# A change to a kernel

A Trainium2 kernel in Tile for eight cores. Each change is traced through the code before it is run; then its result is given, and at the end why.

## The reference

~~~python
import jax, jax.numpy as jnp
from jax import lax
import numpy as np
D_MODEL = 1024
BATCH = 1
SEQ = 512
DEPTH = 2
CHUNK = 64
D_MIX = D_MODEL
GM_WIDTH = D_MIX // 2
GM_HEADS = 8
GM_HEAD_DIM = GM_WIDTH // GM_HEADS
GM_BLOCK = 128
SB_WIDTH = D_MIX - GM_WIDTH
SB_HEADS = 8
SB_HEAD_DIM = SB_WIDTH // SB_HEADS
SB_BLOCK = 128
IN_COLS = 2 * GM_WIDTH + 3 * SB_WIDTH
PEER_HEADS = 8
PEER_QUERY_DIM = 256
PEER_HALF = PEER_QUERY_DIM // 2
N_KEYS = 128
N_EXPERTS = N_KEYS * N_KEYS
PEER_TOPK = 16
PEER_BLOCK = 128
ADA_SCALE = 0.5
EPS = 1e-6
kernel_name = "hybrid_gmlp_stickbreaking_peer_adaln"
def rmsnorm(x, g):
    xf = x.astype(jnp.float32)
    y = xf * lax.rsqrt(jnp.mean(xf * xf, axis=-1, keepdims=True) + EPS)
    return (y * g.astype(jnp.float32)).astype(x.dtype)
def spatial_gating(u, v, ws, bs, v_gain):
    B, S, _ = v.shape
    pos_chunk = jnp.arange(GM_BLOCK) // CHUNK
    mask = pos_chunk[None, :] <= pos_chunk[:, None]
    w = jnp.where(mask[None], ws, jnp.zeros_like(ws))
    vh = v.reshape(B, S // GM_BLOCK, GM_BLOCK, GM_HEADS, GM_HEAD_DIM)
    vh = rmsnorm(vh, v_gain.reshape(GM_HEADS, GM_HEAD_DIM))
    z = jnp.einsum('hts,bnshc->bnthc', w, vh) + bs.T[None, None, :, :, None]
    return u * z.reshape(B, S, GM_WIDTH)
def stick_breaking(q, k, v):
    B, S, H, dh = q.shape
    scale = 1.0 / np.sqrt(dh)
    outs = []
    for i in range(S // SB_BLOCK):
        t0, t1 = i * SB_BLOCK, (i + 1) * SB_BLOCK
        qb, kb, vb = q[:, t0:t1], k[:, :t1], v[:, :t1]
        z = jnp.einsum('bthd,bshd->bhts', qb, kb).astype(jnp.float32) * scale
        t_idx = t0 + jnp.arange(SB_BLOCK)[:, None]
        s_idx = jnp.arange(t1)[None, :]
        causal = s_idx < t_idx
        log_beta = jax.nn.log_sigmoid(z)
        log_keep = jnp.where(causal, jax.nn.log_sigmoid(-z), 0.0)
        later = lax.cumsum(log_keep, axis=3, reverse=True) - log_keep
        a = jnp.where(causal, jnp.exp(log_beta + later), 0.0)
        outs.append(jnp.einsum('bhts,bshd->bthd', a.astype(vb.dtype), vb))
    return jnp.concatenate(outs, axis=1)
def mixer(h, w_in, gm_ws, gm_bs, gm_vnorm, out_norm_a, out_norm_b, w_out):
    B, S, _ = h.shape
    proj = h @ w_in
    a_u, a_v, sq, sk, sv = jnp.split(
        proj, [GM_WIDTH, 2 * GM_WIDTH, 2 * GM_WIDTH + SB_WIDTH, 2 * GM_WIDTH + 2 * SB_WIDTH], axis=-1)
    y_a = spatial_gating(jax.nn.gelu(a_u), jax.nn.gelu(a_v), gm_ws, gm_bs, gm_vnorm)
    hs = (B, S, SB_HEADS, SB_HEAD_DIM)
    y_b = stick_breaking(sq.reshape(hs), sk.reshape(hs), sv.reshape(hs)).reshape(B, S, SB_WIDTH)
    y = jnp.concatenate([rmsnorm(y_a, out_norm_a), rmsnorm(y_b, out_norm_b)], axis=-1)
    return y @ w_out
def peer_ffn(h, wq, k1, k2, u_tab, v_tab):
    B, S, D = h.shape
    hb = h.reshape((B * S) // PEER_BLOCK, PEER_BLOCK, D)
    def block(xb):
        q = (xb @ wq).reshape(PEER_BLOCK, PEER_HEADS, 2, PEER_HALF)
        s1 = jnp.einsum('phd,kd->phk', q[:, :, 0], k1).astype(jnp.float32)
        s2 = jnp.einsum('phd,kd->phk', q[:, :, 1], k2).astype(jnp.float32)
        v1, i1 = lax.top_k(s1, PEER_TOPK)
        v2, i2 = lax.top_k(s2, PEER_TOPK)
        cand = (v1[..., :, None] + v2[..., None, :]).reshape(PEER_BLOCK, PEER_HEADS, PEER_TOPK * PEER_TOPK)
        cand_id = (i1[..., :, None] * N_KEYS + i2[..., None, :]).reshape(PEER_BLOCK, PEER_HEADS, PEER_TOPK * PEER_TOPK)
        top_s, top_pos = lax.top_k(cand, PEER_TOPK)
        eid = jnp.take_along_axis(cand_id, top_pos, axis=-1)
        g = jax.nn.softmax(top_s, axis=-1)
        ue = u_tab[eid]
        ve = v_tab[eid]
        act = jax.nn.gelu(jnp.einsum('pd,phkd->phk', xb, ue))
        return jnp.einsum('phk,phkd->pd', g.astype(xb.dtype) * act, ve)
    return lax.map(block, hb).reshape(B, S, D)
def setup_float32(seed: int = 0) -> dict:
    key = jax.random.key(0)
    ks = jax.random.split(key, 20)
    f32 = jnp.float32
    nrm = lambda k, shape, s: jax.random.normal(k, shape, f32) * s
    L, D = DEPTH, D_MODEL
    return {
        "x": nrm(ks[0], (BATCH, SEQ, D), 1.0),
        "c": nrm(ks[1], (BATCH, D), 1.0),
        "ada_w": nrm(ks[2], (L, D, 6 * D), ADA_SCALE * D ** -0.5),
        "ada_b": nrm(ks[3], (L, 6 * D), 0.02),
        "norm_mix": 1.0 + nrm(ks[4], (L, D), 0.05),
        "norm_ffn": 1.0 + nrm(ks[5], (L, D), 0.05),
        "w_in": nrm(ks[6], (L, D, IN_COLS), D ** -0.5),
        "gm_ws": nrm(ks[7], (L, GM_HEADS, GM_BLOCK, GM_BLOCK), GM_BLOCK ** -0.5),
        "gm_bs": 1.0 + nrm(ks[8], (L, GM_HEADS, GM_BLOCK), 0.1),
        "gm_vnorm": 1.0 + nrm(ks[9], (L, GM_WIDTH), 0.05),
        "out_norm_a": 1.0 + nrm(ks[10], (L, GM_WIDTH), 0.05),
        "out_norm_b": 1.0 + nrm(ks[11], (L, SB_WIDTH), 0.05),
        "w_out": nrm(ks[12], (L, D_MIX, D), D_MIX ** -0.5),
        "peer_wq": nrm(ks[13], (L, D, PEER_HEADS * PEER_QUERY_DIM), D ** -0.5),
        "peer_k1": nrm(ks[14], (L, N_KEYS, PEER_HALF), PEER_HALF ** -0.5),
        "peer_k2": nrm(ks[15], (L, N_KEYS, PEER_HALF), PEER_HALF ** -0.5),
        "peer_u": nrm(ks[16], (L, N_EXPERTS, D), D ** -0.5),
        "peer_v": nrm(ks[17], (L, N_EXPERTS, D), PEER_HEADS ** -0.5),
        "final_norm": 1.0 + nrm(ks[18], (D,), 0.05),
    }
def reference_float32(x, c, ada_w, ada_b, norm_mix, norm_ffn, w_in, gm_ws, gm_bs, gm_vnorm,
              out_norm_a, out_norm_b, w_out, peer_wq, peer_k1, peer_k2, peer_u, peer_v,
              final_norm):
    c_act = jax.nn.silu(c)
    for l in range(DEPTH):
        mod = c_act @ ada_w[l] + ada_b[l]
        sh1, sc1, g1, sh2, sc2, g2 = jnp.split(mod[:, None, :], 6, axis=-1)
        h = rmsnorm(x, norm_mix[l]) * (1.0 + sc1) + sh1
        x = x + g1 * mixer(h, w_in[l], gm_ws[l], gm_bs[l], gm_vnorm[l],
                           out_norm_a[l], out_norm_b[l], w_out[l])
        h = rmsnorm(x, norm_ffn[l]) * (1.0 + sc2) + sh2
        x = x + g2 * peer_ffn(h, peer_wq[l], peer_k1[l], peer_k2[l], peer_u[l], peer_v[l])
    return rmsnorm(x, final_norm)
_drawn_inputs = setup_float32
def setup_float32(seed=0):
    import zlib
    import numpy as np
    out = dict(_drawn_inputs(seed))
    spreads = {}
    factors = {'norm_ffn': 2.988, 'gm_vnorm': 4.664, 'out_norm_a': 3.31, 'out_norm_b': 3.27}
    for name, (base, spread) in spreads.items():
        noise = np.random.default_rng([zlib.crc32(name.encode()), seed]).standard_normal(out[name].shape)
        drawn = base * np.exp(spread * noise) if base else spread * noise
        out[name] = __import__('jax').numpy.asarray(drawn.astype(out[name].dtype))
    for name, factor in factors.items():
        out[name] = (out[name] * factor).astype(out[name].dtype)
    return out
def setup_inputs():
    return {k: jnp.asarray(v).astype(jnp.bfloat16) for k, v in setup_float32(0).items()}
def reference(**inputs):
    out = reference_float32(**{k: v.astype(jnp.float32) for k, v in inputs.items()})
    return jax.tree.map(lambda v: v.astype(jnp.bfloat16), out)
~~~

## The kernel

This version passes the check below. Parts that the changes do not touch are left out, as marked.

~~~python
import heapq
import itertools
import concourse.bass as bass
from concourse import mybir
f32, bf, i32, u16 = mybir.dt.float32, mybir.dt.bfloat16, mybir.dt.int32, mybir.dt.uint16
AF = mybir.ActivationFunctionType
ALU = mybir.AluOpType
AX = mybir.AxisListType
W8 = ("core_a", "core_b", "hbm")
# ... lines 10 to 16 stand in the diff
        "ada_b": (None, W8),
        "gm_ws": (None, W8, None, None),
        "gm_bs": (None, W8, None),
# ... lines 20 to 24 left out
class Plan:
    LAT = 0.16
    def __init__(self, res):
        self.now, self.seq = 0.0, itertools.count()
        self.time, self.free_at, self.ready = [], {}, []
        self.res, self.blocked, self.events, self.waiters = dict(res), {}, set(), {}
    def spawn(self, gen, prio, at=None, pending=None):
        heapq.heappush(self.time, (self.now if at is None else at, next(self.seq), gen, prio, pending))
    def set(self, ev):
        self.events.add(ev)
        for gen, prio in self.waiters.pop(ev, []):
            self.spawn(gen, prio)
    def step(self, gen, prio, pending):
        while True:
# ... lines 39 to 57 left out
            elif cmd == "put":
                if self.blocked.get(arg):
                    p, _, g = heapq.heappop(self.blocked[arg])
# ... lines 61 to 63 left out
            elif cmd == "ev" and arg not in self.events:
                self.waiters.setdefault(arg, []).append((gen, prio))
                return
    def run(self):
        while self.time or self.ready:
            granted = True
            while granted:
                granted = False
                self.ready.sort(key=lambda r: r[:2])
# ... lines 73 to 79 stand in the diff
                        self.grant(gen, prio, eng, cost)
                        granted = True
                        break
# ... lines 83 to 85 left out
            t, _, gen, prio, pending = heapq.heappop(self.time)
            self.now = max(self.now, t)
            if gen is not None:
                self.step(gen, prio, pending)
        assert not self.waiters and not any(self.blocked.values()), (self.waiters, self.blocked)
    def grant(self, gen, prio, eng, cost):
        try:
            nxt = gen.send(eng)
        except StopIteration:
            return
        self.spawn(gen, prio, self.now + cost + self.LAT, nxt)
def V(c):
    return "op", {"V": c}
def A(c):
# ... lines 100 to 105 stand in the diff
    return "get", t
def PUT(t):
    return "put", t
def WAIT(d):
    return "wait", d
def EV(e):
    return "ev", e
def kernel(tc, ins, outs):
    nc = tc.nc
    out = outs[0]
    vec, act, pe, pool_e, sync = nc.vector, nc.scalar, nc.tensor, nc.gpsimd, nc.sync
# ... lines 117 to 123 stand in the diff
         tc.psum_pool(name="psum", bufs=1) as pp:
        def psum(shape, dt, tag, name):
            return pp.tile(shape, dt, tag=tag, bufs={"pu": 2, "pv": 2, "pm": 4}[tag], name=name)
        def pm(shape, dt=f32, name="pm"):
            return psum(shape, dt, "pm", name)
        warm = cp.tile([128, 1], f32, name="warm")
        vec.memset(warm[:], 0.0)
        act.activation(warm[:], warm[:], AF.Gelu_apprx_tanh)
        vrow = cp.tile([128, 128], bf, name="vrow")
        vec.memset(vrow[:], 0.0)
        act.dma_start(out=vrow[0:8, :], in_=ins["c"].rearrange("o (k p) -> (o k) p", p=128))
        act.dma_start(out=vrow[8:20, :], in_=ins["ada_b"].rearrange("l (i p) -> (l i) p", p=128))
# ... lines 136 to 145 stand in the diff
        xsrc = ins["x"][0].rearrange("(j c i) d -> c j i d", j=4, c=8)
        def load_x():
            sync.dma_start(out=xin, in_=xsrc[bass.ds(pid, 1), :, :, :])
        onesf = cp.tile([128, 128], f32, name="onesf")
        vec.memset(onesf[:], 1.0)
        identf = cp.tile([128, 128], f32, name="identf")
        pool_e.affine_select(out=identf[:], in_=onesf[:], pattern=[[-1, 128]], compare_op=ALU.is_equal,
                             fill=0.0, base=0, channel_multiplier=1)
        ident = cp.tile([128, 128], bf, name="ident")
# ... lines 155 to 164 stand in the diff
        vec.memset(zer[:], 0.0)
# ... lines 166 to 171 stand in the diff
        vec.tensor_reduce(out=self32[:], in_=identf[:].rearrange("p (r i) -> p i r", i=16), axis=AX.X, op=ALU.add)
        sel = cp.tile([128, 16], bf, name="sel")
        vec.tensor_copy(sel[:], self32[:])
        issued = []
        def load(nbytes, emit, eff=1.0):
            yield GET("DMA")
            ins_ = emit()
            if ins_ is not None:
                issued.append(ins_.ins)
                if len(issued) > DEPTH:
                    tc.add_manual_dep(issued[-1], issued[-1 - DEPTH].name,
                                      mybir.DependencyInfo(mybir.DependencyClass.Sync, mybir.DependencyReason.DATA),
                                      reason="short DMA queues")
            yield WAIT(nbytes / 330e3 * eff + 0.05)
            yield PUT("DMA")
        adaw, w_in, w_out, wq, kT, wsT, vg = ({} for _ in range(7))
        uT, vt = {}, {}
        def load_ada(l):
            src = ins["ada_w"][l].rearrange("(k p) c -> p k c", p=128)
            for h in range(4):
                def emit(h=h):
                    a = wp.tile([128, 2, 1024], bf, tag=f"vt{4 * l + h}", bufs=1, name=f"adaw{l}_{h}")
                    adaw[l, h] = a
                    return sync.dma_start(out=a[:, :, 0:768], in_=src[:, 2 * h:2 * h + 2, :])
                yield from load(128 * 2 * 768 * 2, emit)
            plan.spawn(modulation(l), (0 if l == 0 else 500), plan.now + 2.0)
        def load_in(l):
            w = wp.tile([128, 8, 320], bf, tag="w_in", bufs=2, name=f"w_in{l}")
            src = ins["w_in"][l].rearrange("(k p) (g h c) -> g p k h c", p=128, g=5, h=8)
# ... lines 201 to 211 left out
        def ws_transpose(l, wsr):
            yield GET("pm")
            yield P(0.07)
# ... lines 215 to 217 left out
            t = wp.tile([128, 128], bf, tag="wsT", bufs=2, name=f"wsT{l}")
            vec.tensor_copy(t[:], p[:])
            vec.memset(t[64:128, 0:64], 0.0)
            wsT[l] = t
# ... lines 222 to 233 stand in the diff
        def load_keys(l):
            def emit():
                wq[l] = wp.tile([128, 8, 256], bf, tag="wq", bufs=1, name=f"wq{l}")
                return sync.dma_start(out=wq[l][:], in_=ins["peer_wq"][l].rearrange("(k p) c -> p k c", p=128))
            yield from load(128 * 4096, emit)
# ... lines 239 to 256 left out
        def load_u(l, prio):
            src = ins["peer_u"][l].rearrange("(e p) d -> p e d", p=128)
            for e2 in range(8):
                yield GET("un")
                box = []
                def emit():
                    un = wk.tile([128, 2, 1024], bf, tag="un", bufs=2, name=f"un{l}_{e2}")
                    box.append(un)
                    return sync.dma_start(out=un[:], in_=src[:, 2 * e2:2 * e2 + 2, :])
                yield from load(128 * 4096, emit)
                plan.spawn(u_transpose(l, e2, box[0], prio), prio, plan.now + 2.0)
# ... lines 268 to 274 stand in the diff
                for kk in range(2):
                    yield P(0.27)
                    if p is None:
                        p = psum([128, 8, 128], bf, "pu", "up")
# ... lines 279 to 285 stand in the diff
                plan.set(("uT", l, e))
            yield PUT("un")
        def load_v(l):
            src = ins["peer_v"][l].rearrange("(e p) d -> p e d", p=128)
            for e2 in range(8):
                if l > 0:
                    yield EV(("v_free", l - 1, e2))
                else:
                    yield EV(("ada", 0 if e2 < 4 else 1))
                def emit():
                    t = wp.tile([128, 2, 1024], bf, tag=f"vt{e2}", bufs=1, name=f"vt{l}_{e2}")
                    vt[l, e2] = t
# ... lines 298 to 303 stand in the diff
        def exchange(dst, src, stream, **pat):
            with tc.collective(replica_groups=GROUPS, shared_outs=[dst], sems=1, stream=stream) as cc:
# ... lines 306 to 312 stand in the diff
        def vectors():
            yield WAIT(3.0)
            yield GET("pm")
            yield P(0.07)
            pvv = pm([128, 64], bf, "pvv")
            pe.transpose(pvv[:], vrow[0:64, :], ident[0:64, 0:64])
            yield V(0.2)
            vec.tensor_copy(vcol[:, 0:36], pvv[:, 0:36])
# ... lines 321 to 326 left out
            vec.scalar_tensor_tensor(sil[:], th[:], 1.0, vcol[:, 0:8], ALU.add, ALU.mult)
            yield V(0.08)
            vec.tensor_scalar(cact[:], sil[:], 0.5, None, ALU.mult)
            yield WAIT(0.0)
            plan.set("vec")
        def vectors2():
            yield WAIT(2.0)
            yield GET("pm")
            yield P(0.07)
# ... lines 336 to 342 stand in the diff
            yield WAIT(2.0)
            yield GET("pm")
            yield P(0.3)
# ... lines 346 to 348 left out
            for j in range(NT):
# ... lines 350 to 354 left out
        def modulation(l):
# ... lines 356 to 382 left out
            a2 = cp.tile([128, 8], f32, name=f"a2_{l}")
            vec.scalar_tensor_tensor(a2[:], mm[:, 32:40], 1.0, vcol[:, 36 + 8 * l:44 + 8 * l], ALU.add, ALU.mult)
            mods[l].update(b2=mm[:, 24:32], a2=a2[:], g2=mm[:, 40:48])
            yield WAIT(0.0)
            plan.set(("mod2", l))
        def bc_k(ap, n):
            return ap.unsqueeze(1).to_broadcast([ap.shape[0], n, ap.shape[1]])
# ... lines 390 to 436 stand in the diff
            h = wk.tile([128, 8, 16], bf, tag="h", bufs=3, name=f"h_{nm}")
            yield V(0.2)
            if b is None:
                vec.tensor_mul(h[:], h1[:], bc_in(a, 16))
            else:
                h2 = wk.tile([128, 8, 16], f32, tag="h2", bufs=3, name=f"h2_{nm}")
                vec.tensor_mul(h2[:], h1[:], bc_in(a, 16))
                yield V(0.2)
                vec.tensor_add(h[:], h2[:], bc_in(b, 16))
            yield GET("e" + tag)
            e = wk.tile([128, 8, 8, 16], bf, tag="e" + tag, bufs={"m": 2, "f": 3}[tag], name=f"e_{nm}")
            exchange(e[:], h[:], "ag" + tag, repeat="R p k i -> S p R k i")
            yield WAIT(2.7)
            yield PUT("norm")
# ... lines 451 to 457 stand in the diff
        def stick(l, j, e, y, done):
            nm = f"{l}_{j}"
# ... lines 460 to 462 left out
            yield GET("pm")
            yield P(0.55)
# ... lines 465 to 488 left out
            eng = yield X(0.07 + 0.067 * n, 0.1 + 0.107 * n)
# ... lines 490 to 512 left out
            for b in range(n):
                yield EV(("sv", l, b))
            yield GET("pm")
            yield P(0.035 * n)
            pyb = pm([128, 64], f32, "pyb")
            for b in range(n):
                pe.matmul(pyb[:], lhsT=aT[:, 128 * b:128 * b + 128], rhs=sv_s[l, b][:], start=(b == 0), stop=(b == j))
            eng = yield X(0.13, 0.1)
# ... lines 521 to 526 stand in the diff
            m = mods.get(l, dict(a1=None, b1=None))
            e = yield from norm_ag(l, j, m["a1"], m["b1"], "m")
            m = mods[l]
# ... lines 530 to 535 stand in the diff
            eng = yield X(0.34, 0.95)
            en = wk.tile([128, 8, 128], bf, tag="en", bufs=1, name=f"en{nm}")
            (vec.tensor_copy if eng == "V" else act.copy)(
                en[:].rearrange("p k (r i) -> p k r i", i=16), e[:].rearrange("p r k i -> p k r i"))
            yield GET("pm")
            yield P(0.8)
# ... lines 542 to 546 left out
            guv = wk.tile([128, 128], f32, tag="guv", bufs=2, name=f"guv{nm}")
# ... lines 548 to 555 left out
            junk = wk.tile([128, 64], f32, tag="junk", bufs=2, name=f"junk{nm}")
            ssv = wk.tile([128, 1], f32, tag="ssv", bufs=2, name=f"ssv{nm}")
            act.activation(junk[:], guv[:, 64:128], AF.Square, accum_out=ssv[:])
            rv = yield from rsqrt(ssv[:], 64, [128, 1], "v" + nm, "v")
            yield V(0.2)
            vh = wk.tile([128, 64], bf, tag="vh", bufs=2, name=f"vh{nm}")
            vec.scalar_tensor_tensor(vh[:], guv[:, 64:128], rv, vg[l][:], ALU.mult, ALU.mult)
            yield GET("pm")
            yield P(0.04)
# ... lines 565 to 573 stand in the diff
            py = pm([128, 128], bf, "py")
# ... lines 575 to 607 stand in the diff
            yield GET("pm")
            pq = None
            for h in range(2):
                yield P(0.54)
                if pq is None:
# ... lines 613 to 615 left out
                              start=(k == 0), stop=(k == 7))
            yield A(0.27)
# ... lines 618 to 625 stand in the diff
            psc = pm([128, 2, 128], f32, "psc")
            for h in range(2):
                pe.matmul(psc[:, h, :], lhsT=qs[:, h, :], rhs=kT[l][:, h, :], start=True, stop=True)
            yield A(0.27)
            s = wk.tile([128, 2, 128], f32, tag="s", bufs=2, name=f"s{nm}")
            act.copy(s[:], psc[:])
# ... lines 632 to 672 left out
            ab = wk.tile([128, 2, 16], u16, tag="ab", bufs=2, name=f"ab{nm}")
# ... lines 674 to 701 left out
            yield WAIT(1.9)
            yield PUT("topk")
            yield GET("gs")
            yield V(0.1)
            prf = wk.tile([128, 3, 16], f32, tag="prf", bufs=2, name=f"prf{nm}")
            vec.tensor_copy(prf[:], prr[:])
            gs = wk.tile([128, 8, 16, 16], bf, tag="gs", bufs=1, name=f"gs{nm}")
            done = []
# ... lines 710 to 721 stand in the diff
            gr = wk.tile([128, 8, 16, 16], bf, tag="gr", bufs=2, name=f"gr{nm}")
            exchange(gr[:], gs[:], "g", rearrange="R p S e i -> S p R e i")
            yield WAIT(3.2)
            yield PUT("gs")
            return gr
        def softmax(l, j, dd, trip):
            nm = f"{l}_{j}"
            yield A(0.11)
# ... lines 730 to 740 left out
            vec.scalar_tensor_tensor(ex[:], tt[:], 1.0, rden[:], ALU.add, ALU.mult, accum_out=se[:])
            yield V(0.08)
            rs = wk.tile([128, 1], f32, tag="rs", bufs=2, name=f"rs{nm}")
            vec.reciprocal(rs[:], se[:])
            yield V(0.14)
# ... lines 746 to 752 stand in the diff
            for z in range(4):
                pe.matmul(pg[:, z, :], lhsT=ob[:, z, :], rhs=oa[:, z, :], start=True, stop=True)
            eng = yield X(0.6, 0.48)
            dst = gs[:, :, :, 4 * q:4 * q + 4].rearrange("p s e z -> p z (s e)")
            (vec.tensor_copy if eng == "V" else act.copy)(dst, pg[:])
            yield PUT("pm")
            plan.set(done)
        ats = {}
        def experts_in(l, j, e):
            yield GET("act")
            at = wk.tile([128, 16, 128], bf, tag="act", bufs=2, name=f"act{l}_{j}")
            ats[l, j] = at
            for q in range(4):
                for z in range(4):
                    yield EV(("uT", l, 4 * q + z))
                yield GET("pu")
                p = None
                for z in range(4):
                    yield P(0.54)
                    if p is None:
                        p = psum([128, 4, 128], f32, "pu", "pu")
# ... lines 774 to 782 stand in the diff
                plan.set(("act", l, j, q))
            yield PUT("ef")
        def experts_out(l, j, gr):
            nm = f"{l}_{j}"
            n = l * NT + j
            for q in range(4):
                yield EV(("act", l, j, q))
            at = ats[l, j]
# ... lines 791 to 798 stand in the diff
            pr = wk.tile([128, 1024], bf, tag="prs", bufs=2, name=f"prs{nm}")
            exchange(pr[:], pb[:], "p", rearrange="R (S i) f -> S (R i) f")
            yield WAIT(2.7)
            yield GET("pm")
            yield P(0.24)
            pf = pm([128, 8, 16], f32, "pf")
            for k in range(8):
                pe.matmul(pf[:, k, :], lhsT=pr[:, 128 * k:128 * k + 128], rhs=sel[:], start=True, stop=True)
# ... lines 807 to 817 left out
        def half(l, j, h, at, pb):
            for q in range(4):
                yield EV(("wa", l, j, q))
            for e2 in range(8):
                yield EV(("vt", l, e2))
            yield GET("pv")
            p = None
            for q in range(4):
                yield EV(("wa", l, j, q))
                for e2 in (2 * q, 2 * q + 1):
                    yield EV(("vt", l, e2))
                    yield P(0.53)
                    if p is None:
                        p = psum([128, 512], f32, "pv", "pv")
# ... lines 832 to 846 stand in the diff
            vec.tensor_copy(en[:].rearrange("p k (r i) -> p k r i", i=16), e[:].rearrange("p r k i -> p k r i"))
            yield GET("pm")
            yield P(0.55)
            p = pm([128, 8, 128], bf, "pfin")
            for k in range(8):
                pe.transpose(p[:, k, :], en[:, k, :], ident[:])
            yield GET("pb")
            yield X(0.4, 0.5)
            fo = wk.tile([128, 8, 128], bf, tag="pb", bufs=2, name=f"fo{j}")
# ... lines 856 to 862 left out
            yield PUT("pb")
        def chain(j):
            yield EV(("x", j))
            for l in range(L):
                if l:
                    yield EV(("mod", l))
                n = l * NT + j
                yield "prio", 10 * n
# ... lines 871 to 877 stand in the diff
        def loads():
            yield from load_ada(0)
            yield from load(64 * 2048, load_x)
            plan.spawn(tokens(), 1)
            yield from load_in(0)
            yield from load(16384, late_vectors)
            plan.spawn(vectors2(), 5)
            yield from load_out(0)
            yield from load_keys(0)
# ... lines 887 to 904 stand in the diff
            plan.run()
        print("planned", plan.now)
~~~

## The check

Each version is built for the chip and then run in the instruction-level simulator with its race detector on. The run must end, and the outputs must be finite and agree with the reference within bounds. A version can fail by a data race, a semaphore race, a deadlock, NaN or inf, wrong values, a read of memory that it has not written, or a refusal by the build. The simulator fills memory that was never written with NaN and refuses most reads of bytes that still belong to an earlier tile. Tile gives a tile its slot at its first write; tiles of one tag take their slots in the order in which the code first writes them, while other ready work may be reordered; a deadlock over slots is found when the kernel is built.

## Change 1, to the kernel above

~~~diff
--- before.py
+++ after.py
@@ -10,7 +10,9 @@
 EPS = 1e-6
 GROUPS = [list(range(8))]
 L, D, NT = 2, 1024, 4
-SKEW = 20.0
+SKEW = 10.0
+UOFF = 15
+UX = 8
 def input_shard_spec():
     return {
         "ada_w": (None, None, W8),
@@ -73,7 +75,7 @@
                 for n, (prio, _, opts, gen) in enumerate(self.ready):
                     free = [(c, e) for e, c in opts.items() if self.free_at.get(e, 0.0) <= self.now + 1e-9]
                     if free:
-                        cost, eng = min(free)
+                        cost, eng = min(free, key=lambda f: (f[1] != "A", f))
                         del self.ready[n]
                         self.free_at[eng] = self.now + cost
                         heapq.heappush(self.time, (self.now + cost, next(self.seq), None, prio, None))
@@ -100,6 +102,8 @@
     return "op", {"A": c}
 def P(c):
     return "op", {"P": c}
+def G(c):
+    return "op", {"G": c}
 def X(v, a):
     return "op", {"V": v, "A": a}
 def GET(t):
@@ -117,7 +121,7 @@
     pid = sync.partition_id()
     DEPTH = 3
     plan = Plan({"pm": 4, "pu": 2, "pv": 2, "un": 2, "ef": 3, "em": 2, "act": 2, "gr": 2, "DMA": 1,
-                 "en": 1, "stick": 1, "mix": 2, "topk": 1, "gs": 1, "norm": 3, "pb": 2})
+                 "en": 1, "stick": 1, "mix": 2, "topk": 1, "gs": 1, "norm": 3, "pb": 2, "om": 1, "prm": 1})
     with tc.sbuf_pool(name="const", bufs=1) as cp, \
          tc.sbuf_pool(name="wts", bufs=1) as wp, \
          tc.sbuf_pool(name="work", bufs=2) as wk, \
@@ -136,10 +140,10 @@
         act.dma_start(out=vrow[20:36, :], in_=ins["norm_mix"].rearrange("l (k p) -> (l k) p", p=128))
         def late_vectors():
             sync.dma_start(out=vrow2[0:16, :], in_=ins["norm_ffn"].rearrange("l (k p) -> (l k) p", p=128))
-            sync.dma_start(out=vrow2[16:32, 0:64], in_=ins["out_norm_a"].rearrange("l (r c) -> (l r) c", c=64))
-            sync.dma_start(out=vrow2[16:32, 64:128], in_=ins["out_norm_b"].rearrange("l (r c) -> (l r) c", c=64))
-            sync.dma_start(out=vrow2[32:34, :], in_=ins["gm_bs"].rearrange("l h p -> (l h) p"))
-            sync.dma_start(out=vrow2[34:42, :], in_=ins["final_norm"].rearrange("(k p) -> k p", p=128))
+            sync.dma_start(out=vrow2[16:18, 0:64], in_=ins["out_norm_a"].rearrange("l (r c) -> r l c", c=64)[bass.ds(pid, 1), :, :])
+            sync.dma_start(out=vrow2[16:18, 64:128], in_=ins["out_norm_b"].rearrange("l (r c) -> r l c", c=64)[bass.ds(pid, 1), :, :])
+            sync.dma_start(out=vrow2[18:20, :], in_=ins["gm_bs"].rearrange("l h p -> (l h) p"))
+            sync.dma_start(out=vrow2[20:28, :], in_=ins["final_norm"].rearrange("(k p) -> k p", p=128))
         vrow2 = cp.tile([64, 128], bf, name="vrow2")
         vec.memset(vrow2[:], 0.0)
         xin = wk.tile([128, 2048], bf, tag="un", bufs=2, name="xin")[0:64, 0:D]
@@ -155,10 +159,6 @@
         vec.tensor_copy(ident[:], identf[:])
         ones = cp.tile([128, 128], bf, name="ones")
         vec.memset(ones[:], 1.0)
-        blk = cp.tile([128, 128], bf, name="blk")
-        vec.memset(blk[:], 0.0)
-        vec.memset(blk[0:64, 0:64], 1.0)
-        vec.memset(blk[64:128, 64:128], 1.0)
         iota = cp.tile([128, 128], bf, name="iota")
         pool_e.iota(iota[:], pattern=[[1, 128]], base=0, channel_multiplier=0, allow_small_or_imprecise_dtypes=True)
         zer = cp.tile([128, 128], f32, name="zer")
@@ -166,6 +166,10 @@
         masknf = wk.tile([128, 128], f32, tag="h1", bufs=3, name="masknf")
         pool_e.affine_select(out=masknf[:], in_=zer[:], pattern=[[-1, 128]], compare_op=ALU.is_gt,
                              fill=-1e30, base=0, channel_multiplier=1)
+        mhalf = cp.tile([128, 2], f32, name="mhalf")
+        vec.memset(mhalf[:], -0.5)
+        iotap = cp.tile([128, 1], f32, name="one1")
+        vec.memset(iotap[:], 1.0)
         maskn = cp.tile([128, 128], bf, name="maskn")
         vec.tensor_copy(maskn[:], masknf[:])
         self32 = cp.tile([128, 16], f32, name="self32")
@@ -222,12 +226,12 @@
             yield PUT("pm")
             plan.set(("mixw", l))
         def load_out(l):
-            wo = wp.tile([128, 8, 1024], bf, tag="w_out", bufs=2, name=f"w_out{l}")
-            so = ins["w_out"][l].rearrange("(ab r c) d -> ab c r d", ab=2, c=64)
-            for h in range(2):
-                for ab in range(2):
-                    yield from load(64 * 4 * 2048, lambda: sync.dma_start(
-                        out=wo[64 * ab:64 * ab + 64, 4 * h:4 * h + 4, :], in_=so[ab, :, 4 * h:4 * h + 4, :]))
+            wo = wp.tile([128, 1024], bf, tag="w_out", bufs=2, name=f"w_out{l}")
+            so = ins["w_out"][l].rearrange("(ab r c) d -> ab r c d", ab=2, c=64)
+            def emit():
+                sync.dma_start(out=wo[0:64, :], in_=so[0, bass.ds(pid, 1), :, :])
+                return sync.dma_start(out=wo[64:128, :], in_=so[1, bass.ds(pid, 1), :, :])
+            yield from load(128 * 2048, emit)
             w_out[l] = wo
             yield WAIT(2.0)
             plan.set(("w_out", l))
@@ -268,7 +272,7 @@
         def u_transpose(l, e2, un, prio):
             for z in range(2):
                 e = 2 * e2 + z
-                if l > 0:
+                if l > 0 and e >= UX:
                     yield EV(("u_free", l - 1, e))
                 yield GET("pu")
                 p = None
@@ -279,7 +283,7 @@
                     for k in range(4 * kk, 4 * kk + 4):
                         pe.transpose(p[:, k, :], un[:, z, 128 * k:128 * k + 128], ident[:])
                 eng = yield X(0.6, 0.9)
-                t = wp.tile([128, 8, 128], bf, tag=f"uT{e}", bufs=1, name=f"uT{l}_{e}")
+                t = wp.tile([128, 8, 128], bf, tag=f"uT{e + 16 * (l > 0 and e < UX)}", bufs=1, name=f"uT{l}_{e}")
                 (vec.tensor_copy if eng == "V" else act.copy)(t[:], p[:])
                 uT[l, e] = t
                 yield PUT("pu")
@@ -298,6 +302,11 @@
                     return sync.dma_start(out=t[:], in_=src[:, 2 * e2:2 * e2 + 2, :])
                 yield from load(128 * 4096, emit)
                 plan.spawn(later(2.0, ("vt", l, e2)), 0)
+        uses = {}
+        def used(ev):
+            uses[ev] = uses.get(ev, 0) + 1
+            if uses[ev] == NT:
+                plan.set(ev)
         def later(d, ev):
             yield WAIT(d)
             plan.set(ev)
@@ -306,7 +315,7 @@
                 (recv,) = cc.sems
                 inc = cc.remote_dma_broadcast_einops(dst, src, remote_sem=recv, **pat)
                 cc.wait_inc(recv, inc, acquire=[dst])
-        vcol = cp.tile([128, 128], f32, name="vcol")
+        vcol = cp.tile([128, 64], f32, name="vcol")
         cact = cp.tile([128, 8], bf, name="cact")
         xt = [cp.tile([128, 8, 16], f32, name=f"x{j}") for j in range(NT)]
         mods = {}
@@ -336,7 +345,7 @@
             pvv = pm([128, 64], bf, "pvv")
             pe.transpose(pvv[:], vrow2[:], ident[0:64, 0:64])
             yield V(0.2)
-            vec.tensor_copy(vcol[:, 36:78], pvv[:, 0:42])
+            vec.tensor_copy(vcol[:, 36:64], pvv[:, 0:28])
             yield PUT("pm")
             plan.set("vec2")
         def tokens():
@@ -390,47 +399,43 @@
         def bc_in(ap, n):
             return ap.unsqueeze(2).to_broadcast([ap.shape[0], ap.shape[1], n])
         def rsqrt(ss, n, shape, nm, tag):
-            yield V(0.09)
+            yield V(0.08)
             x1 = wk.tile(shape, f32, tag="rs_x" + tag, bufs=3, name=f"rsx_{nm}")
             vec.tensor_scalar(x1[:], ss, 1.0 / n, EPS, ALU.mult, ALU.add)
-            yield V(0.09)
-            yi = wk.tile(shape, i32, tag="rs_i" + tag, bufs=3, name=f"rsi_{nm}")
-            vec.tensor_scalar(yi[:], x1[:].bitcast(i32), 1, None, ALU.arith_shift_right)
-            yield V(0.09)
-            y0 = wk.tile(shape, i32, tag="rs_y0" + tag, bufs=3, name=f"rsy0_{nm}")
-            vec.tensor_scalar(y0[:], yi[:], -1.0, float(0x5F3759DF), ALU.mult, ALU.add)
-            y = y0[:].bitcast(f32)
-            for it in range(2):
-                yield V(0.09)
-                t = wk.tile(shape, f32, tag="rs_t" + tag, bufs=3, name=f"rst_{nm}{it}")
-                vec.tensor_mul(t[:], y, y)
-                yield V(0.09)
-                m = wk.tile(shape, f32, tag="rs_m" + tag, bufs=3, name=f"rsm_{nm}{it}")
-                vec.scalar_tensor_tensor(m[:], t[:], -0.5, x1[:], ALU.mult, ALU.mult)
-                yield V(0.09)
-                y2 = wk.tile(shape, f32, tag=f"rs_y{it + 1}" + tag, bufs=3, name=f"rsy_{nm}{it}")
-                vec.scalar_tensor_tensor(y2[:], m[:], 1.5, y, ALU.add, ALU.mult)
-                y = y2[:]
-            return y
-        def rstd(src, lhs, n, nm):
+            yield G(0.34 + 0.165 * shape[1])
+            y = wk.tile(shape, f32, tag="rs_y" + tag, bufs=3, name=f"rsy_{nm}")
+            pool_e.tensor_tensor(y[:], x1[:], mhalf[0:shape[0], 0:shape[1]], ALU.pow)
+            return y[:]
+        def spread(r, m, nm):
+            yield G(0.3 * m)
+            dg = wk.tile([16, m, 16], f32, tag=f"dg{m}", bufs=3, name=f"dg_{nm}")
+            for i in range(m):
+                pool_e.tensor_scalar(dg[:, i, :], identf[0:16, 0:16], r[:, i:i + 1], None, ALU.mult)
+            yield GET("pm")
+            yield P(0.12)
+            p = pm([128, m, 16], f32, "prow")
+            pe.matmul(p[:], lhsT=onesf[0:16, :], rhs=dg[:], start=True, stop=True)
+            return p
+        def rstd(src, n, nm):
             yield GET("norm")
             yield A(0.2)
             sq = wk.tile([128, 8, 16], bf, tag="xsq", bufs=3, name=f"xsq_{nm}")
             act.activation(sq[:], src, AF.Square)
             yield GET("pm")
             yield P(0.22)
-            p = pm([128, 16], f32, "pss")
+            p = pm([16, 1], f32, "pss")
             for k in range(8):
-                pe.matmul(p[:], lhsT=lhs[:], rhs=sq[:, k, :], start=(k == 0), stop=(k == 7))
-            r = yield from rsqrt(p[:], n, [128, 16], nm, "w")
-            yield PUT("pm")
-            return r
+                pe.matmul(p[:], lhsT=sq[:, k, :], rhs=ones[:, 0:1], start=(k == 0), stop=(k == 7))
+            r = yield from rsqrt(p[:], n, [16, 1], nm, "w")
+            yield PUT("pm")
+            return (yield from spread(r, 1, nm))
         def norm_ag(l, j, a, b, tag):
             nm = f"{tag}{l}_{j}"
-            r = yield from rstd(xt[j][:], ones, D, nm)
+            r = yield from rstd(xt[j][:], D, nm)
             yield V(0.2)
             h1 = wk.tile([128, 8, 16], f32, tag="h1", bufs=3, name=f"h1_{nm}")
-            vec.tensor_mul(h1[:], xt[j][:], bc_k(r, 8))
+            vec.tensor_mul(h1[:], xt[j][:], bc_k(r[:, 0, :], 8))
+            yield PUT("pm")
             if l == 0 and tag == "m":
                 yield EV(("mod", 0))
                 a, b = mods[0]["a1"], mods[0]["b1"]
@@ -451,7 +456,7 @@
             return e
         def resid(j, p, g, nm):
             yield V(0.53)
-            t = wk.tile([128, 8, 16], f32, tag="res", bufs=2, name=f"res_{nm}")
+            t = wk.tile([128, 8, 16], f32, tag="res2", bufs=2, name=f"res_{nm}")
             vec.tensor_mul(t[:], p, bc_in(g, 16))
             vec.tensor_add(xt[j][:], xt[j][:], t[:])
         kT_s, sv_s = {}, {}
@@ -521,6 +526,12 @@
             (vec.tensor_copy if eng == "V" else act.copy)(y[:, 64:128], pyb[:])
             yield PUT("pm")
             plan.set(done)
+        def half_ss(y, om, ab, done):
+            yield A(0.24)
+            junk = wk.tile([128, 64], bf, tag="junk2", bufs=3, name="junk_y")
+            act.activation(junk[:], y[:, 64 * ab:64 * ab + 64], AF.Square,
+                           accum_out=om[:, 2048:2052].bitcast(f32)[:, ab:ab + 1])
+            plan.set(done)
         def mixer(l, j):
             nm = f"{l}_{j}"
             n = 10 * (l * NT + j)
@@ -530,6 +541,8 @@
             yield EV(("mixw", l))
             w = w_in[l]
             y = wk.tile([128, 128], bf, tag="y", bufs=2, name=f"y{nm}")
+            yield GET("om")
+            om = wk.tile([128, 2052], bf, tag="om", bufs=1, name=f"om{nm}")
             plan.spawn(stick(l, j, e, y, ("stick", l, j)), n)
             yield GET("mix")
             yield GET("en")
@@ -565,9 +578,11 @@
             pz = pm([128, 64], f32, "pz")
             pe.matmul(pz[:], lhsT=wsT[l][:], rhs=vh[:], start=True, stop=True)
             yield V(0.2)
-            vec.scalar_tensor_tensor(y[:, 0:64], pz[:], vcol[:, 68 + l:69 + l], guv[:, 0:64], ALU.add, ALU.mult)
-            yield PUT("pm")
+            vec.scalar_tensor_tensor(y[:, 0:64], pz[:], vcol[:, 54 + l:55 + l], guv[:, 0:64], ALU.add, ALU.mult)
+            yield PUT("pm")
+            plan.spawn(half_ss(y, om, 0, ("ssa", l, j)), n)
             yield EV(("stick", l, j))
+            plan.spawn(half_ss(y, om, 1, ("ssb", l, j)), n)
             yield PUT("em")
             yield GET("pm")
             yield P(0.07)
@@ -575,33 +590,69 @@
             pe.transpose(py[:], y[:], ident[:])
             yield A(0.16)
             yT = wk.tile([128, 128], bf, tag="yT", bufs=2, name=f"yT{nm}")
-            act.copy(yT[:], py[:])
-            yr = wk.tile([128, 8, 16], bf, tag="yr", bufs=3, name=f"yr{nm}")
-            exchange(yr[:], yT[:].rearrange("p (s i) -> p s i", i=16), "y", rearrange="R p S i -> S p R i")
-            yield PUT("pm")
-            yield WAIT(2.0)
+            act.mul(yT[:], py[:], vcol[:, 52 + l:53 + l])
+            yield PUT("pm")
+            yield EV(("w_out", l))
+            yield EV(("ssb", l, j))
+            yield EV(("ssa", l, j))
+            for h in range(2):
+                for ab in range(2):
+                    plan.spawn(out_part(l, yT, om, ab, h, ("om", l, j, 2 * h + ab)), n)
+            for q in range(4):
+                yield EV(("om", l, j, q))
             yield PUT("mix")
-            ry = yield from rstd(yr[:], blk, 512, "y" + nm)
+            yield GET("prm")
+            prm = wk.tile([128, 2052], bf, tag="prm", bufs=1, name=f"prm{nm}")
+            exchange(prm[:], om[:], "y", rearrange="R (S i) f -> S (R i) f")
+            yield WAIT(3.3)
+            yield PUT("om")
+            plan.spawn(out_sums(l, j, prm, ("os", l, j)), n)
+            yield GET("pm")
+            yield P(0.1)
+            pss = pm([16, 2], f32, "pss")
+            pe.matmul(pss[:], lhsT=self32[:], rhs=prm[:, 2048:2052].bitcast(f32), start=True, stop=True)
+            r2 = yield from rsqrt(pss[:], 512, [16, 2], "y" + nm, "y")
+            yield PUT("pm")
+            ry = yield from spread(r2, 2, "y" + nm)
             yield V(0.2)
-            yn1 = wk.tile([128, 8, 16], f32, tag="h1", bufs=3, name=f"yn1{nm}")
-            vec.tensor_mul(yn1[:], yr[:], bc_k(ry, 8))
-            yield V(0.2)
-            yn = wk.tile([128, 8, 16], bf, tag="yn", bufs=2, name=f"yn{nm}")
-            vec.tensor_mul(yn[:], yn1[:], bc_in(vcol[:, 52 + 8 * l:60 + 8 * l], 16))
-            yield EV(("w_out", l))
-            yield PUT("norm")
-            yield GET("pm")
-            po = None
-            for d4 in range(4):
-                yield P(0.43)
-                if po is None:
-                    po = pm([128, 8, 16], f32, "po")
-                for dk in range(2 * d4, 2 * d4 + 2):
-                    for r in range(8):
-                        pe.matmul(po[:, dk, :], lhsT=w_out[l][:, r, 128 * dk:128 * dk + 128], rhs=yn[:, r, :],
-                                  start=(r == 0), stop=(r == 7))
-            yield from resid(j, po[:], m["g1"], "o" + nm)
-            yield PUT("pm")
+            rys = wk.tile([128, 2, 16], f32, tag="rys", bufs=2, name=f"rys{nm}")
+            vec.tensor_copy(rys[:], ry[:])
+            yield PUT("pm")
+            yield EV(("os", l, j))
+            yield PUT("prm")
+            po = osum[l, j]
+            yield V(0.75)
+            t = wk.tile([128, 2, 8, 16], f32, tag="res", bufs=1, name=f"res_o{nm}")
+            for ab in range(2):
+                vec.tensor_mul(t[:, ab], po[:, ab], bc_k(rys[:, ab, :], 8))
+            vec.tensor_add(t[:, 0], t[:, 0], t[:, 1])
+            yield PUT("pm")
+            yield V(0.53)
+            t2 = wk.tile([128, 8, 16], f32, tag="res2", bufs=2, name=f"res_g{nm}")
+            vec.tensor_mul(t2[:], t[:, 0], bc_in(m["g1"], 16))
+            vec.tensor_add(xt[j][:], xt[j][:], t2[:])
+        osum = {}
+        def out_part(l, yT, om, ab, h, done):
+            yield GET("pm")
+            yield P(0.27)
+            p = pm([128, 512], f32, "pop")
+            pe.matmul(p[:], lhsT=yT[64 * ab:64 * ab + 64, :], rhs=w_out[l][64 * ab:64 * ab + 64, 512 * h:512 * h + 512],
+                      start=True, stop=True)
+            eng = yield X(0.6, 0.48)
+            o = om[:, 1024 * ab + 512 * h:1024 * ab + 512 * h + 512]
+            (vec.tensor_copy if eng == "V" else act.copy)(o, p[:])
+            yield PUT("pm")
+            plan.set(done)
+        def out_sums(l, j, prm, done):
+            yield GET("pm")
+            yield P(0.45)
+            po = pm([128, 2, 8, 16], f32, "po")
+            for ab in range(2):
+                for k in range(8):
+                    pe.matmul(po[:, ab, k, :], lhsT=prm[:, 1024 * ab + 128 * k:1024 * ab + 128 * k + 128], rhs=sel[:],
+                              start=True, stop=True)
+            osum[l, j] = po
+            plan.set(done)
         def gate(l, j, e):
             nm = f"{l}_{j}"
             yield EV(("keyw", l))
@@ -618,8 +669,7 @@
             qs = wk.tile([128, 2, 128], bf, tag="qs", bufs=2, name=f"qs{nm}")
             act.copy(qs[:], pq[:])
             yield PUT("pm")
-            if j == NT - 1:
-                plan.set(("wq_free", l))
+            used(("wq_free", l))
             yield GET("topk")
             yield GET("pm")
             yield P(0.15)
@@ -710,12 +760,15 @@
             for q in range(4):
                 oa = wk.tile([128, 4, 128], bf, tag="oa", bufs=2, name=f"oa{nm}{q}")
                 ob = wk.tile([128, 4, 128], bf, tag="ob", bufs=2, name=f"ob{nm}{q}")
+                plan.spawn(hot_act(ob, prf, q, ("ob", l, j, q, "a")), 10 * (l * NT + j))
+                plan.spawn(hot_pool(ob, prf, q, ("ob", l, j, q, "g")), 10 * (l * NT + j))
                 for z in range(4):
                     i = 4 * q + z
-                    yield V(0.23)
-                    pool_e.tensor_scalar(ob[:, z, :], iota[:], prf[:, 1, i:i + 1], None, ALU.is_equal)
+                    yield V(0.23 if z < 3 else 0.39)
                     vec.tensor_scalar(oa[:, z, :], iota[:], prf[:, 0, i:i + 1], prf[:, 2, i:i + 1], ALU.is_equal, ALU.mult)
-                plan.spawn(gate_rows(oa, ob, gs, q, ("g", l, j, q)), 10 * (l * NT + j), plan.now + 0.5)
+                    if z == 3:
+                        vec.tensor_scalar(ob[:, z, :], iota[:], prf[:, 1, i:i + 1], None, ALU.is_equal)
+                plan.spawn(gate_rows(l, j, oa, ob, gs, q, ("g", l, j, q)), 10 * (l * NT + j), plan.now + 0.5)
             for q in range(4):
                 yield EV(("g", l, j, q))
             yield GET("gr")
@@ -746,7 +799,23 @@
             vec.tensor_scalar(trip[:, 2, :], ex[:], rs[:], None, ALU.mult)
             yield WAIT(0.0)
             plan.set(("smax", l, j))
-        def gate_rows(oa, ob, gs, q, done):
+        def hot_act(ob, prf, q, done):
+            yield A(0.6)
+            d2 = wk.tile([128, 2, 128], bf, tag="d2", bufs=2, name="d2")
+            for z in range(2):
+                i = 4 * q + z
+                act.activation(d2[:, z, :], iota[:], AF.Square, scale=-1.0, bias=prf[:, 1, i:i + 1])
+            yield A(0.4)
+            act.activation(ob[:, 0:2, :], d2[:], AF.Relu, scale=-1.0, bias=1.0)
+            plan.set(done)
+        def hot_pool(ob, prf, q, done):
+            yield G(0.58)
+            i = 4 * q + 2
+            pool_e.tensor_scalar(ob[:, 2, :], iota[:], prf[:, 1, i:i + 1], None, ALU.is_equal)
+            plan.set(done)
+        def gate_rows(l, j, oa, ob, gs, q, done):
+            yield EV(("ob", l, j, q, "a"))
+            yield EV(("ob", l, j, q, "g"))
             yield GET("pm")
             yield P(0.28)
             pg = pm([128, 4, 128], f32, "pg")
@@ -774,9 +843,8 @@
                     for k in range(8):
                         pe.matmul(p[:, z, :], lhsT=uT[l, 4 * q + z][:, k, :], rhs=e[:, :, k, :],
                                   start=(k == 0), stop=(k == 7))
-                if j == NT - 1:
-                    for z in range(4):
-                        plan.set(("u_free", l, 4 * q + z))
+                for z in range(4):
+                    used(("u_free", l, 4 * q + z))
                 yield A(0.48)
                 act.activation(at[:, 4 * q:4 * q + 4, :], p[:], AF.Gelu_apprx_tanh)
                 yield PUT("pu")
@@ -791,8 +859,8 @@
             plan.spawn(weigh(l, j, at, gr), 10 * n)
             yield GET("pb")
             pb = wk.tile([128, 1024], bf, tag="pb", bufs=2, name=f"pb{nm}")
-            plan.spawn(half(l, j, 0, at, pb), 1000 + 10 * n - 15)
-            plan.spawn(half(l, j, 1, at, pb), 1000 + 10 * n - 14)
+            plan.spawn(half(l, j, 0, at, pb), 1000 + 10 * n)
+            plan.spawn(half(l, j, 1, at, pb), 1000 + 10 * n + 1)
             for h in range(2):
                 yield EV(("pb", l, j, h))
             yield PUT("act")
@@ -832,15 +900,15 @@
                     for e in (2 * e2, 2 * e2 + 1):
                         pe.matmul(p[:], lhsT=at[:, e, :], rhs=vt[l, e2][:, e % 2, 512 * h:512 * h + 512],
                                   start=(e == 0), stop=(e == 15))
-                    if j == NT - 1 and h == 1:
-                        plan.set(("v_free", l, e2))
+                    if h == 1:
+                        used(("v_free", l, e2))
             eng = yield X(0.6, 0.48)
             (vec.tensor_copy if eng == "V" else act.copy)(pb[:, 512 * h:512 * h + 512], p[:])
             yield PUT("pv")
             plan.set(("pb", l, j, h))
         od = out[0].rearrange("(j r i) d -> j (r i) d", j=4, r=8)
         def final(j):
-            e = yield from norm_ag(L, j, vcol[:, 70:78], None, "m")
+            e = yield from norm_ag(L, j, vcol[:, 56:64], None, "m")
             yield GET("en")
             yield V(0.34)
             en = wk.tile([128, 8, 128], bf, tag="en", bufs=1, name=f"efin{j}")
@@ -871,7 +939,7 @@
                 yield from mixer(l, j)
                 yield EV(("mod2", l))
                 e = yield from norm_ag(l, j, mods[l]["a2"], mods[l]["b2"], "f")
-                plan.spawn(experts_in(l, j, e), 900 if j == NT - 1 and l == 0 else 1000 + 10 * n)
+                plan.spawn(experts_in(l, j, e), 1000 + 10 * n + UOFF)
                 gr = yield from gate(l, j, e)
                 yield from experts_out(l, j, gr)
             yield from final(j)
@@ -887,18 +955,19 @@
             yield from load_u(0, 3000)
             yield from load_ada(1)
             yield from load_v(0)
-            yield EV(("vt", 0, 7))
             yield from load_in(1)
             yield from load_out(1)
+            yield from load_u(1, 3001)
+        def loads_k1():
             yield EV(("wq_free", 0))
             yield from load_keys(1)
-            yield from load_u(1, 1035)
         def loads_v1():
             yield EV(("v_free", 0, 0))
             yield from load_v(1)
         plan.spawn(vectors(), 0)
         plan.spawn(loads(), 0)
         plan.spawn(loads_v1(), 0)
+        plan.spawn(loads_k1(), 0)
         for j in range(NT):
             plan.spawn(chain(j), 10 * j, SKEW * j)
         with tc.manual_schedule(engines={mybir.EngineType.PE, mybir.EngineType.Activation, mybir.EngineType.DVE, mybir.EngineType.SP}):
~~~

### Trace

1. The diff, hunk by hunk.
- Header: `SKEW`, new `UOFF`, `UX`.
- `run`: an op offering two engines prefers "A".
- New command `G`; new plan tokens "om" 1 and "prm" 1.
- `late_vectors`: rows of `vrow2` renumbered, out_norm rows picked by `pid`.
- `blk` removed; `mhalf` and `iotap` added.
- `load_out`: `wo` shrinks from [128, 8, 1024] to [128, 1024], loaded by two DMAs indexed with `pid`.
- `u_transpose`: for l = 1 and e < 8, tags `uT16` to `uT23`.
- `used` counter for the free events; `vcol` cut to 64 columns.
- `rsqrt` uses `ALU.pow` on `pool_e`; `spread` is new; `rstd` swaps its operands.
- `resid` uses tag "res2".
- Mixer: `half_ss`, `om`, `prm`, `out_part`, `out_sums` replace the gather of y.
- Gate: one-hot rows split over three engines.
- Priorities, and the order of the loads (`loads_k1`).

2. `late_vectors` and `vcol`. Rows 0:16 hold norm_ffn, 16:18 the two out_norm halves, 18:20 gm_bs, 20:28 final_norm. The copy is `vcol[:, 36:64], pvv[:, 0:28]`, 28 columns on each side. Row 16 lands in column 52, row 18 in 54, row 20 in 56. The readers are `vcol[:, 52 + l:53 + l]`, `vcol[:, 54 + l:55 + l]` and `vcol[:, 56:64]`, and modulation reads `36 + 8 * l`. All agree. The source `"l (r c) -> r l c"` with `bass.ds(pid, 1)` on its first dim gives [1, 2, 64], 128 elements, for `vrow2[16:18, 0:64]`, also 128. Here the dynamic index falls on r, as the per-core channel slice needs. Closed.

3. `load_out`. Does each DMA's source match its destination? The view is `so = ins["w_out"][l].rearrange("(ab r c) d -> ab r c d", ab=2, c=64)`. A layer of w_out has 1024 rows. The old loads took `so[ab, :, 4 * h:4 * h + 4, :]` for h = 0, 1 with 64 partitions, so ab = 2, c = 64, r = 8, d = 1024, and the old `so` was [2, 64, 8, 1024]. The added `so` line reads `ab r c d`; the order was changed to put r second.

4. The new source is `so[0, bass.ds(pid, 1), :, :]`. Index 0 removes ab. The dynamic slice of length 1 then falls on the next dim, which is r and not c. What remains is [1, 64, 1024], 65536 elements. The destination is `wo[0:64, :]`, 64 × 1024 = 65536 elements. The second DMA, `wo[64:128, :]` from `so[1, bass.ds(pid, 1), :, :]`, has the same 65536 against 65536.

5. Can this be a legal reinterpretation, like the `x` load? `xsrc[bass.ds(pid, 1), :, :, :]` is [1, 4, 16, 1024], 65536 elements, into `xin` of [64, 1024], also 65536. There only the grouping of dims differs. Here too the counts are equal, 65536 on each side. With `ab r c d` the source is [1, 64, 1024], which is what `out_part` assumes when it contracts `yT[64 * ab:64 * ab + 64, :]` against the same 64 rows of `w_out[l]`. A copy whose two sides name different numbers of elements has no meaning, and `sync.dma_start` receives it while the kernel is being traced. It is met by `yield from load_out(0)` on every core. Finding, likely: an operand refusal in the build. Were it accepted, `wo` would hold the right rows.

6. `rsqrt` and `spread`. `x1` is written by VectorE into SBUF; `pool_e.tensor_tensor(y[:], x1[:], mhalf[...], ALU.pow)` reads only SBUF, so the Trainium skill's rule (PSUM page) that GpSimd cannot touch PSUM is kept. `mhalf` is [128, 2], and widths 1 and 2 are used. Whether `pow` is accepted on that engine, the Trainium skill does not say. In `spread`, `dg` is [16, m, 16] and the matmul contracts 16 partitions on both sides into [128, m, 16]. Column i of `r` scales the diagonal, so every partition receives the token's value. Closed.

7. `rstd` in the plan. Its sum is [16, 1], put back before `spread` takes its own "pm"; `norm_ag` puts that one after `h1`. The "norm" token is taken once and put once, and the mixer no longer takes or puts it. Balanced.

8. Mixer resources. `om` is taken under a single token and put only after the exchange into `prm`; a second `om` cannot be created earlier. `prm` is held until `os`, by when both `pss` and the `po` matmuls have been issued, so slot reuse follows code order. In "pm", `po` is taken in `out_sums` and put by the mixer after `t`; `pss` and `prow` are each put. Only one chain can hold `prm`, so four chains cannot all sit on a `po` while waiting for `pss`. No cycle appears.

9. Bytes in `om`: 2052 bf16 is 4104 bytes; columns 2048:2052 start at byte 4096 and read as two fp32. `half_ss` writes column 0 and column 1, and `out_part` writes 512-column pieces at 0, 512, 1024 and 1536. All 2052 columns are written before the exchange, because `om` waits on four pieces and on `ssa` and `ssb`. Closed.

10. After the exchange, partition R·16 + i holds source R's partial for token i. `sel` and `self32` sum over R. `po` of [128, 2, 8, 16] fp32 is 1024 bytes, within a 2 KiB bank. The normaliser multiplies after the sum over cores and the gain is applied to `yT` before it, which equals the reference.

11. Free events. Four chains call `used` for u, and four times with h == 1 for v, matching NT = 4. Half 0 of the last chain could trail half 1, but it is spawned first and at a lower priority number. The extra `uT` tags take 8 × 2 KiB = 16 KiB, while `w_out` gives back 2 × 14 = 28 KiB, so space is not the obvious limit.

12. One-hot rows: `Relu(1 - d²)` on integer differences gives 1 at zero and 0 elsewhere. ScalarE writes z 0 and 1, GpSimd 2, VectorE 3. `gate_rows` waits for the two spawned events; the VectorE write precedes its spawn. Closed.

13. Weighing. The refusal in `load_out` is likely, independent of schedule, and met while the kernel is traced, before the simulator starts. `pow` on GpSimd and the order of half 0 are only possible concerns. The forecast is a refusal by the build at the w_out load.

Verdict before the run: the build refuses it (chance of passing: 4 in 100).

### Result

The version produced NaN or inf.

~~~text
concourse.bass_interp.WorkerFailure: Worker process crashed during simulation: 2 (exit code 1), 3 (exit code 1), 5 (exit code 1)
Worker 2 raised bass_rust.NonfiniteError: om0_0_342 has 1 nan elements, 0.0030458089668615983%
(The other workers' errors are in this exception's `raised`, and on stderr.)
~~~

## Trying a fix

The message names `om0_0_342`: 1 NaN in 0.0030458%, or one element of 32832 = 16 × 2052. That is one 16-row slice of `om` for one receiver, as `exchange(prm[:], om[:], "y", ...)` sends it. `half_ss` stores two fp32 sums in columns 2048:2052 of this bf16 tile. Read as bf16, the low half of an fp32 is mantissa bits, and it reads as NaN when bf16's exponent field comes out all ones: 254 of 65536 patterns. The sum itself can be finite. The change's bf16 `om` and `prm` set this off. The exchange must move fp32 words: a packed pair takes its exponent from its high, finite bf16. Typing both tiles fp32 does this and leaves plain tiles as the collective's operands. The refusal that step 5 expected at `load_out` did not come, so that load is left alone.

~~~diff
--- before.py
+++ after.py
@@ -531,5 +531,5 @@
             junk = wk.tile([128, 64], bf, tag="junk2", bufs=3, name="junk_y")
             act.activation(junk[:], y[:, 64 * ab:64 * ab + 64], AF.Square,
-                           accum_out=om[:, 2048:2052].bitcast(f32)[:, ab:ab + 1])
+                           accum_out=om[:, 1024 + ab:1025 + ab])
             plan.set(done)
         def mixer(l, j):
@@ -543,5 +543,5 @@
             y = wk.tile([128, 128], bf, tag="y", bufs=2, name=f"y{nm}")
             yield GET("om")
-            om = wk.tile([128, 2052], bf, tag="om", bufs=1, name=f"om{nm}")
+            om = wk.tile([128, 1026], f32, tag="om", bufs=1, name=f"om{nm}")
             plan.spawn(stick(l, j, e, y, ("stick", l, j)), n)
             yield GET("mix")
@@ -603,5 +603,5 @@
             yield PUT("mix")
             yield GET("prm")
-            prm = wk.tile([128, 2052], bf, tag="prm", bufs=1, name=f"prm{nm}")
+            prm = wk.tile([128, 1026], f32, tag="prm", bufs=1, name=f"prm{nm}")
             exchange(prm[:], om[:], "y", rearrange="R (S i) f -> S (R i) f")
             yield WAIT(3.3)
@@ -611,5 +611,5 @@
             yield P(0.1)
             pss = pm([16, 2], f32, "pss")
-            pe.matmul(pss[:], lhsT=self32[:], rhs=prm[:, 2048:2052].bitcast(f32), start=True, stop=True)
+            pe.matmul(pss[:], lhsT=self32[:], rhs=prm[:, 1024:1026], start=True, stop=True)
             r2 = yield from rsqrt(pss[:], 512, [16, 2], "y" + nm, "y")
             yield PUT("pm")
@@ -640,5 +640,5 @@
                       start=True, stop=True)
             eng = yield X(0.6, 0.48)
-            o = om[:, 1024 * ab + 512 * h:1024 * ab + 512 * h + 512]
+            o = om[:, 512 * ab + 256 * h:512 * ab + 256 * h + 256].bitcast(bf)
             (vec.tensor_copy if eng == "V" else act.copy)(o, p[:])
             yield PUT("pm")
@@ -650,5 +650,5 @@
             for ab in range(2):
                 for k in range(8):
-                    pe.matmul(po[:, ab, k, :], lhsT=prm[:, 1024 * ab + 128 * k:1024 * ab + 128 * k + 128], rhs=sel[:],
+                    pe.matmul(po[:, ab, k, :], lhsT=prm[:, 512 * ab + 64 * k:512 * ab + 64 * k + 64].bitcast(bf), rhs=sel[:],
                               start=True, stop=True)
             osum[l, j] = po
~~~

Each row keeps its 4104 bytes. Every fp32 word sent is either a finite sum or two finite bf16 values, so the finiteness test stays on and finds nothing. New risk lies in the narrowing bitcast from fp32 to bf16, which no printed line used before. Wrong values, from the w_out rows of step 4 for one, or a race further on may have been hidden by the early stop. A pass is somewhat more likely than not. Chance of passing: 72 in 100.

The patched version passed the check.

The run confirms that typing `om` and `prm` as fp32 quiets the check; the patched version was not run on a chip. The bytes sent are the same, so the program does as before. No order is added and no overlap given up. "The exchange must move fp32 words" is too strong: a separate fp32 tile for the sums would also do. An exponent field of all ones is also not enough for a NaN: 256 patterns have it, of which 254 read as NaN and two as infinity. No other printed exchange carries packed fp32. The six edits were tested only together.

## Why change 1 failed

The deciding rule is read from the message's count, 2052 elements to a row, and the patch bears it out: finiteness is tested in the dtype in which an access reads the tile, whatever its bytes stand for. Before the change the "y" exchange sent only `yT`, a tile of genuine bf16 values, and the sums of squares were formed after it, so no fp32 word crossed under a bf16 name.

On a chip the exchange copies the same bytes between equal dtypes and the matmul reads them back as fp32, so only the checker objects.

The trace in hindsight. Step 9 visited the place: "columns 2048:2052 start at byte 4096 and read as two fp32", and closed once every column was written. It did not ask in which dtype the next reader takes them. `exchange(prm[:], om[:], ...)` carries no bitcast, whereas the `pss` matmul does; that contrast was printed.

Steps 5 and 13 called the `w_out` load a likely refusal. The run went through that load's build, and the patched version, which leaves `load_out` alone, passes, so the refusal is disproved. The counts of steps 3 and 4 follow from the added `so` line as printed, `ab r c d`: the print and the run agree there. With r second the source is [1, 64, 1024], 65536 elements, equal to `wo[0:64, :]`, and `out_part` needs exactly that. Step 6's doubt about `ALU.pow` is answered the same way: the patch does not touch it, and the patched version passes. The element and byte counts in step 9 hold on recount.

To carry over. When a change packs fp32 values into a bf16 tile by `bitcast`, list every later access that takes the tile in its declared dtype, transfers included, and ask whether the fp32 low halves can read there as NaN or infinity under a simulator that checks finiteness.
